# A change to a kernel

A Trainium2 kernel in raw Bass. Each change is traced through the code before it is run; then its result is given, and at the end why.

## The inputs

From the reference program:

~~~python
D_MODEL = 1024
BATCH = 1
SEQ = 512
DEPTH = 1
DEC_BATCH = 8
DEC_SEQ = 8
PAST_LEN = 2048
PAGE_SIZE = 128
D_MIX = D_MODEL
A_HEADS = 4
A_DK = 128
A_DV = 128
A_WIDTH = A_HEADS * A_DV
B_HEADS = 8
B_DH = 64
B_WIDTH = B_HEADS * B_DH
IDX_HEADS = 16
IDX_DIM = 64
TOPK_MAX = 256
ROPE_THETA = 500000.0
B_ROT = B_DH // 4
IDX_ROT = IDX_DIM // 4
HGRN_CHUNK = 64
Q_BLOCK = 128
LN_EPS = 1e-5
ALPHA = (2.0 * DEPTH) ** 0.25
BETA = (8.0 * DEPTH) ** -0.25
IN_WIDTHS = (A_HEADS * A_DK, A_HEADS * A_DK, A_WIDTH, A_WIDTH,
             B_WIDTH, B_WIDTH, B_WIDTH, B_WIDTH,
             IDX_HEADS * IDX_DIM, IDX_DIM, IDX_HEADS)
IN_OFFSETS = tuple(sum(IN_WIDTHS[: i + 1]) for i in range(len(IN_WIDTHS) - 1))
D_IN = sum(IN_WIDTHS)
kernel_name = "hymba_hgrn2_dsa_deepnorm_step"
_drawn_inputs = setup_inputs
def setup_inputs(seed: int = 0) -> dict:
    key = jax.random.key(seed)
    ks = jax.random.split(key, 16)
    n_pages = PAST_LEN // PAGE_SIZE
    n_used = DEC_BATCH * n_pages
    n_pool = (n_used * 5) // 4
    f32 = jnp.float32
    nrm = lambda k, shape, s: s * jax.random.normal(k, shape, f32)
    page_table = jax.random.permutation(ks[0], n_pool)[:n_used].reshape(DEC_BATCH, n_pages).astype(jnp.int32)
    return {
        "x_prompt": nrm(ks[1], (BATCH, SEQ, D_MODEL), 1.0),
        "x_sample": nrm(ks[2], (DEC_BATCH, DEC_SEQ, D_MODEL), 1.0),
        "cache_k": nrm(ks[3], (n_pool, DEPTH, PAGE_SIZE, B_HEADS, B_DH), 1.0),
        "cache_v": nrm(ks[4], (n_pool, DEPTH, PAGE_SIZE, B_HEADS, B_DH), 1.0),
        "cache_kidx": nrm(ks[5], (n_pool, DEPTH, PAGE_SIZE, IDX_DIM), 1.0),
        "state_hgrn": nrm(ks[6], (DEPTH, DEC_BATCH, A_HEADS, A_DK, A_DV), 0.5),
        "page_table": page_table,
        "w_in": nrm(ks[7], (DEPTH, D_MODEL, D_IN), D_MODEL ** -0.5),
        "hgrn_lb_logits": nrm(ks[8], (DEPTH + 1, A_HEADS * A_DK), 0.5),
        "hgrn_norm_g": 1.0 + nrm(ks[9], (DEPTH, A_DV), 0.02),
        "idx_norm_g": 1.0 + nrm(ks[10], (DEPTH, IDX_DIM), 0.02),
        "idx_norm_b": nrm(ks[11], (DEPTH, IDX_DIM), 0.02),
        "w_out": nrm(ks[12], (DEPTH, D_MIX, D_MODEL), BETA * D_MIX ** -0.5),
        "ln_g": 1.0 + nrm(ks[13], (DEPTH, D_MODEL), 0.02),
        "ln_b": nrm(ks[14], (DEPTH, D_MODEL), 0.02),
    }
def setup_inputs(seed=0):
    import zlib
    import numpy as np
    out = dict(_drawn_inputs(seed))
    spreads = {}
    factors = {'cache_k': 3.409,
     'cache_v': 2.709,
     'cache_kidx': 2.885,
     'hgrn_norm_g': 23.886,
     'idx_norm_b': 2.765,
     'ln_g': 7.447,
     'ln_b': 7.844}
    for name, (base, spread) in spreads.items():
        noise = np.random.default_rng([zlib.crc32(name.encode()), seed]).standard_normal(out[name].shape)
        drawn = base * np.exp(spread * noise) if base else spread * noise
        out[name] = __import__('jax').numpy.asarray(drawn.astype(out[name].dtype))
    for name, factor in factors.items():
        out[name] = (out[name] * factor).astype(out[name].dtype)
    return out
~~~

## The kernel

This version passes the check below. Parts that the changes do not touch are left out, as marked.

~~~python
from contextlib import ExitStack
import numpy as np
import concourse.bass as bass
from concourse import mybir
ALU = mybir.AluOpType
ACT = mybir.ActivationFunctionType
F32 = mybir.dt.float32
BF16 = mybir.dt.bfloat16
I32 = mybir.dt.int32
U8 = mybir.dt.uint8
AX = mybir.AxisListType
P = 128
D = 1024
SEQ = 512
NSEQ, NNEW = 8, 8
NS = NSEQ * NNEW
TOK = SEQ + NS
NT = SEQ // P
KC = D // P
HA = 4
HB, DH = 8, 64
HI = 16
PAGE, NPG = 128, 16
PAST = PAGE * NPG
W2 = HB * DH
LS = PAST + NS
# ... lines 27 to 31 left out
ROT = 8
# ... lines 33 to 35 left out
CH = 64
# ... lines 37 to 42 left out
    half = ROT
# ... lines 44 to 60 left out
    pick = np.zeros((NS, NSEQ, 4, 32), np.float32)
# ... lines 62 to 78 left out
class Tally:
    def __init__(self, eng, sem, n=0):
        self.eng, self.sem, self.n = eng, sem, n
    def add(self, ins):
        ins.then_inc(self.sem, 1)
        self.n = self.n + 1
    def wait(self):
        self.eng.wait_ge(self.sem, self.n)
    def link(self, ins):
        self.add(ins)
        self.wait()
def hybrid_step(nc, x_prompt, x_sample, cache_k, cache_v, cache_kidx, state_hgrn, page_table,
# ... lines 91 to 98 left out
    with ExitStack() as ctx:
        def sb(name, shape, dt=F32):
            return ctx.enter_context(nc.sbuf_tensor(name, shape, dt))
        def sem(name):
            return ctx.enter_context(nc.semaphore(name))
        def sems(name, n):
            return [sem(f"{name}{i}") for i in range(n)]
        ident = sb("ident", [P, P])
# ... lines 107 to 109 left out
        pick = sb("pick", [NS, NSEQ * P], BF16)
        sameq = sb("sameq", [P, NS])
        runs = sb("runs", [P, HA * (TOK // NNEW + 2 * (SEQ // 16))])
# ... lines 113 to 119 left out
        kT = late[:, 0:4 * TOK].rearrange("p (c n) -> p c n", c=4)
        qT = late[:, 4 * TOK:8 * TOK].rearrange("p (c n) -> p c n", c=4)
# ... lines 122 to 124 left out
        v_tok = sb("v_tok", [P, NT + 1, W2])
        bias_s = sb("bias_s", [NS, LS], BF16)
# ... lines 127 to 129 left out
        ARENA = 25600
        arena = sb("arena", [P, ARENA])
        at = [0]
        def carve(n):
            a = at[0]
            at[0] += n
            assert at[0] <= ARENA, at[0]
            return arena[:, a:a + n]
        psum = ctx.enter_context(nc.psum_tensor("banks", [P, 8, 512], F32))
        at[0] = 0
        qi_tok = carve((NT + 1) * D).rearrange("p (t n) -> p t n", n=D)
        k_tok = qi_tok[:, :, 0:W2]
        q_tok = qi_tok[:, :, W2:D]
# ... lines 143 to 162 left out
        SCORES = at[0]
        S = carve(LS)[0:NS]
# ... lines 165 to 184 left out
        roped = sem("roped")
        wrep_ok = sem("wrep_ok")
# ... lines 187 to 193 stand in the diff
        kw, kw_out = sem("kw"), sem("kw_out")
        wseq_ok, rel, relu_ok, comb, rel_n, relun_ok, comb_n = (sem("wseq_ok"), sem("rel"), sem("relu_ok"), sem("comb"),
# ... lines 196 to 207 left out
        GB_, IA_, GA_ = 6, 7, 8
# ... lines 209 to 211 left out
        RB = 3
# ... lines 213 to 220 left out
        SLOT = {x: n for n, x in enumerate(ORDER)}
        FIRST_TILE = {g: [x for x in ORDER if x[0] == g][0] for g in range(1, GB_)}
# ... lines 223 to 231 stand in the diff
        aT = carve((NT + 1) * D).rearrange("p (t n) -> p t n", n=D)
        osb = carve(NSEQ * P).rearrange("p (s n) -> p s n", n=P)
        KEEP2 = at[0]
        qa, ky = aF[:, 0:HA], aF[:, HA:2 * HA]
# ... lines 236 to 268 stand in the diff
        FEATURES = [4, 5, 6, 7, 0, 1, 2, 3]
        BY_TOKEN = {g: [(g, t, h) for t in range(NT) for h in range(2)] + [(g, NT, 0)] for g in (GB_, IA_)}
        UNITS = (BY_TOKEN[GB_][2:] + [("f", i, h) for i in FEATURES[:4] for h in range(2)] + BY_TOKEN[IA_]
                 + [("f", i, h) for i in FEATURES[4:] for h in range(2)])
        assert len(UNITS) == NG
        FILLS = ([(GB_, t) for t in range(NT + 1)] + [("f", i, h) for i in FEATURES[:4] for h in range(2)]
                 + [(IA_, t) for t in range(NT + 1)] + [("f", i, h) for i in FEATURES[4:] for h in range(2)]
                 + [(GA_, t) for t in range(NT + 1)])
        FILL_NO = {x: n for n, x in enumerate(FILLS)}
        def q_no(n):
            return 5 * (n // 4) + n % 4
        def page_loads(e, cache, buf, arrived, n):
            for i in range(4):
                pg = e.value_load(pages[0:1, 4 * n + i:4 * n + i + 1], min_val=0, max_val=NPAGES - 1)
                e.dma_start(buf[n % 2][:, i, :],
                            cache[bass.ds(pg, 1), 0].rearrange("a p h d -> p (a h d)")).then_inc(arrived[n % 2], 16)
# ... lines 285 to 384 left out
        with nc.Block() as block:
            @block.sync
            def _(sp):
                sp.dma_start(pages[:], page_table.rearrange("s g -> (s g)").rearrange("(a n) -> a n", a=1)).then_inc(pages_in, 16)
                load_x_half(sp, 0, range(NT + 1))
                sp.dma_start(gki[:, 0, :], idx_norm_g.partition_broadcast(P)).then_inc(ki_par_in, 16)
                sp.dma_start(gki[:, 1, :], idx_norm_b.partition_broadcast(P)).then_inc(ki_par_in, 16)
                sp.dma_start(rope[:], c_rope).then_inc(ki_par_in, 16)
                for dst, src in ((sameq, c_sameq), (own, c_own), (pick_f, c_pick), (tri, c_tri)):
                    sp.dma_start(dst[:], src).then_inc(const_in, 16)
                for a in range(2):
                    for h in range(HA):
                        sp.dma_start(lbl[:, a, h:h + 1], hgrn_lb_logits[a, h * P:(h + 1) * P].unsqueeze(1)).then_inc(lb_in, 16)
# ... lines 398 to 406 stand in the diff
                sp.wait_ge(v_free, NG)
                sp.dma_start(seqcols, c_seqcols).then_inc(par_in, 16)
                sp.wait_ge(o_ok, NSEQ)
                def load_x(t):
                    sp.dma_start(xr[t % 2][0:ROWS[t]], xp_rows[t] if t < NT else xs_rows).then_inc(xr_in[t % 2], 16)
                load_x(0)
                load_x(1)
                sp.wait_ge(fill, len(FILLS))
                for c in range(2):
                    sp.dma_start(wo[c], wo_rows[:, 4 * c:4 * c + 4]).then_inc(wo_in, 16)
                sp.wait_ge(ke_ok, len(UPDATES))
                sp.dma_start(lng, ln_g.partition_broadcast(P)).then_inc(ln_in, 16)
                sp.dma_start(lnb, ln_b.partition_broadcast(P)).then_inc(ln_in, 16)
                sp.wait_ge(lpv, NA)
                sp.dma_start(s0, state_hgrn[0].rearrange("s h k v -> k s h v")).then_inc(s0_in, 16)
                sp.wait_ge(st_ok, HA * NC)
# ... lines 423 to 463 left out
            def _(pe):
# ... lines 465 to 530 left out
                def combine(s):
                    pe.wait_ge(relu_ok, 4 * s + 4)
                    for k in range(4):
                        mm = pe.matmul(psum[32 * k:32 * k + 32, CB + s // 4, :], w_seq[:, s, :],
                                       relu_s[s % 2][:, k * 512:(k + 1) * 512], start=(s % 4 == 0), stop=(s % 4 == 3),
                                       skip_group_check=True)
# ... lines 537 to 547 left out
                for s in range(NSEQ):
                    mm = pe.matmul(psum[:, TB, s * NNEW:(s + 1) * NNEW], qis[0:DH, s].rearrange("p h q -> p (h q)"),
                                   kiT[0:DH, SEQ + s * NNEW:SEQ + (s + 1) * NNEW], start=True, stop=True,
                                   skip_group_check=True)
# ... lines 552 to 555 left out
                def turn_queries(g, t):
                    if t == QT0:
                        pe.wait_ge(s_ok, 9)
                        pe.wait_ge(roped, ROPED_QI)
# ... lines 560 to 575 left out
                def turn(x, bank):
# ... lines 577 to 583 stand in the diff
                                          ident[0:ROWS[t], 0:ROWS[t]])
                    mm.then_inc(tr2, 1)
                def relevance_and_turns(g, t):
                    turns = TURN_AT[t] if g == 5 else []
                    for x in turns[0:1]:
                        turn(x, RB)
                    prompt_relevance(g, t)
                    for x in turns[1:2]:
                        turn(x, RB)
                pe.wait_ge(relu_ok, 4 * NSEQ)
# ... lines 594 to 632 stand in the diff
                    if n:
                        pe.wait_ge(p_ev, q_no(n - 1) + 1)
                    for i in range(4):
                        mm = pe.transpose(psum[:, PTB, i * P:(i + 1) * P], probs[n % 2][:, i * P:(i + 1) * P], ident[:])
                    mm.then_inc(p_tr, 1)
                def values(n):
                    s, g = n // 4, n % 4
                    pe.wait_ge(p_ev, q_no(n) + 1)
                    pe.wait_ge(v_in[n % 2], 64 * (n // 2) + 64)
                    if g == 0 and s:
                        pe.wait_ge(o_ok, s)
                    for i in range(4):
                        for j in range(4):
                            mm = pe.matmul(psum[32 * j:32 * j + 16, OB, g * P:(g + 1) * P],
                                           pT[n % 2][:, i * P + 32 * j:i * P + 32 * j + 16],
                                           v_buf[n % 2][:, i, j * P:(j + 1) * P], start=(i == 0), stop=(i == 3),
                                           skip_group_check=True)
# ... lines 650 to 661 stand in the diff
                    if chunks[0] == 0:
                        pe.wait_ge(wf_in[m % 2], 16 * (m // 2) + 16)
                        pe.wait_ge(fill_ev, n)
                    for c in chunks:
                        mm = pe.matmul(psum[:, FB, 0:HALF], w_f[m % 2][:, c, :], xT[:, c, half * HALF:(half + 1) * HALF],
                                       start=(c == 0), stop=(c == KC - 1), skip_group_check=True)
# ... lines 668 to 683 left out
                def unit(n, part):
# ... lines 685 to 687 left out
                    elif i == NT:
# ... lines 689 to 692 left out
                pe.wait_ge(proj_ev, max(n for n in range(len(ORDER)) if n % PB == FB) + 1)
# ... lines 694 to 706 stand in the diff
                    if n:
                        turn_probs(n - 1)
# ... lines 709 to 733 stand in the diff
                    if n >= 2:
                        pe.wait_ge(lv_ev, n - 1)
                    if n == 0:
                        pe.wait_ge(fill_ev, FILL_NO[GA_, 1] + 1)
# ... lines 738 to 745 left out
                    for h in range(HA):
                        for a in range(2 if c < NT else 1):
                            c0 = c * P + a * CH
                            mm = pe.matmul(psum[a * CH:(a + 1) * CH, 1 + n % 2, h * CH:(h + 1) * CH], kk[:, h, c0:c0 + CH],
                                           qq[:, h, c0:c0 + CH], start=True, stop=True, skip_group_check=True)
                    mm.then_inc(lv, 1)
# ... lines 752 to 759 stand in the diff
                    r = DH * (h % 2)
                    pe.matmul(psum[:, 3 + a % 2, 0:(b + 1) * P], qT[r:r + DH, h // 2, b * P:(b + 1) * P],
                              kT[r:r + DH, h // 2, 0:(b + 1) * P], start=True, stop=True).then_inc(lg, 1)
# ... lines 763 to 779 left out
                def turn_back(n, piece, r, width):
                    if n >= 2:
                        pe.wait_ge(turned_ev, n - 1)
                    for c in range(4):
                        src = piece(c)
# ... lines 785 to 824 left out
                def within_chunks(t):
# ... lines 826 to 829 left out
                    for h in range(HA):
                        for a in range(2):
                            r, out = chunk_out(t, a)
                            mm = pe.matmul(out[:, h * P:(h + 1) * P], sc[r, t, h * CH:(h + 1) * CH],
                                           ia[r, t, h * P:(h + 1) * P], start=(h == 0), stop=(t == 0 and a == 0),
                                           skip_group_check=True)
                def from_before(t):
                    for a in range(2):
# ... lines 838 to 842 left out
                        for h in range(HA):
                            mm = pe.matmul(out[:, h * P:(h + 1) * P], qE[:, h, cc * CH:(cc + 1) * CH],
                                           states[(cc - 1) % 2][:, h * P:(h + 1) * P], start=False, stop=True,
                                           skip_group_check=True)
# ... lines 847 to 943 left out
            def turned_out(e, copy, done, x, bank):
                dst, t = (kT, qT)[x[0] == "q"], x[1]
                e.wait_ge(tr2, TURN_NO[x] + 1)
                copy(dst[:, :, t * P:t * P + ROWS[t]],
                     psum[:, bank, :].rearrange("p (c n) -> p c n", c=4)[:, :, 0:ROWS[t]]).then_inc(done, 1)
# ... lines 949 to 976 left out
            def _(act):
# ... lines 978 to 999 left out
                for a in range(2):
                    ins = queries_apart(nc.scalar.copy, 1, a)
# ... lines 1002 to 1064 left out
                def filled(x, bank=FB):
                    n = FILL_NO[x]
                    act.wait_ge(fill, n + 1)
                    if x[0] == "f":
                        _, i, h = x
                        nc.scalar.copy(aF[:, i, h * HALF:(h + 1) * HALF], psum[:, bank, 0:HALF]).then_inc(fill_ev, 1)
                        return
                    g, t = x
                    dest = {GB_: gB, IA_: ia, GA_: ga}[g]
                    if t < NT:
                        nc.scalar.copy(dest[:, t, :], psum[:, bank, :]).then_inc(fill_ev, 1)
                        return
                    for a in range(2):
                        ins = nc.scalar.copy(dest[0:NS, t, a * 256:(a + 1) * 256], psum[a * NS:a * NS + NS, bank, 0:256])
                        if a == 0:
                            ins.then_inc(act_own, 1)
                    halves_out[0] += 1
# ... lines 1082 to 1111 stand in the diff
                for n in range(NG + 1):
                    if n:
# ... lines 1114 to 1122 stand in the diff
                            m = FEATURES.index(i)
                            if h == 1 and m + 2 < len(FEATURES):
                                load_wf(m + 2)
                        elif h == 1 or i == NT:
# ... lines 1127 to 1141 stand in the diff
                    if a >= 2:
                        act.wait_ge(ltr, a - 1)
                        act.wait_ge(lout, a - 3) if a >= 4 else None
                    w = (b + 1) * P
                    nc.scalar.activation(prb[a % 2][:, 0:w], lgt[a % 2][:, 0:w], ACT.Exp, bias=nm4[:, a % 4:a % 4 + 1],
                                         scale=-1.0, accum_out=rs4[:, a % 4:a % 4 + 1]).then_inc(lex, 1)
                def probs_out(a):
                    act.wait_ge(ltr, a + 1)
                    if a >= 2:
                        act.wait_ge(lpv, a - 1)
                    w = (a % NT + 1) * P
                    nc.scalar.copy(prT[a % 2][:, 0:w], psum[:, 5 + a % 2, 0:w]).then_inc(ltr_ev, 1)
                def keys_back(t):
                    act.wait_ge(turned, t + 1)
                    nc.scalar.copy(kdT[0:ROWS[t], t, :], psum[0:ROWS[t], t % 2, :]).then_inc(turned_ev, 1)
# ... lines 1157 to 1218 left out
            def _(dve):
# ... lines 1220 to 1251 left out
                for a, op in ((0, ALU.mult), (1, ALU.add)):
                    ins = nc.vector.tensor_tensor(kin, kin, gki[:, a, :].unsqueeze(1).to_broadcast([P, NT + 1, DH]), op)
# ... lines 1254 to 1258 left out
                def both(cols, view):
                    for h in range(2):
                        ins = nc.vector.tensor_copy(cols(h), view)
# ... lines 1262 to 1293 left out
                nc.vector.tensor_tensor(S[:, PAST:], S[:, PAST:], own[:, 1, :], ALU.add).then_inc(topk, 1)
# ... lines 1295 to 1302 left out
                dve.wait_ge(topk, 2 * (TOPK_S // 8) + 1)
# ... lines 1304 to 1336 stand in the diff
                    me.link(nc.vector.tensor_tensor_reduce(scaled[a], cexp[a], sums[a], 1.0, 0.0, ALU.mult, ALU.add,
                                                           total[a]))
                    me.link(nc.vector.reciprocal(rtotal[a], total[a]))
                    me.add(nc.vector.tensor_scalar(cexp[a], cexp[a], rtotal[a], None, ALU.mult))
                def gather_out(s):
                    share = cexp[s % 2]
                    me.wait()
                    dve.wait_ge(v_free, 4 * s + 4)
                    dve.wait_ge(pv, s + 1)
                    me.link(nc.vector.tensor_scalar(acc, psum[:, OB, 0:P], share[:, 0:1], None, ALU.mult))
                    for g in (1, 2, 3):
                        me.link(nc.vector.scalar_tensor_tensor(acc, psum[:, OB, g * P:(g + 1) * P], share[:, g:g + 1],
                                                               acc, ALU.mult, ALU.add))
                    nc.vector.scalar_tensor_tensor(osb[:, s, :], psum[:, MB, M_O], share[:, 4:5],
                                                   acc, ALU.mult, ALU.add).then_inc(o_ok, 1)
                def lower_bound():
                    dve.wait_ge(lb_ok, 2)
                    me.link(nc.vector.tensor_tensor(lbc, lbt[:, 0], lbt[:, 1], ALU.add))
# ... lines 1355 to 1375 stand in the diff
                    if k == 0:
                        dve.wait_ge(sp_ok, 3)
                    dve.wait_ge(topk, base + max(k - 2, 0))
                    if step % 2 == 0:
                        nc.vector.max(best[:, b, :], SP[b]).then_inc(topk, 1)
                    else:
                        nc.vector.match_replace(SP[b], best[:, b, :], SP[b], TAKEN).then_inc(topk, 1)
# ... lines 1383 to 1410 stand in the diff
                    if more:
# ... lines 1412 to 1414 left out
                        strike(3 * n + 2)
                    if n == NG // 2:
                        lower_bound()
                def prompt_bias():
                    dve.wait_ge(topk, base + 3 * NG)
# ... lines 1420 to 1422 left out
                    me.wait()
# ... lines 1424 to 1426 left out
                    me.wait()
# ... lines 1428 to 1431 left out
                def input_key():
                    dve.wait_ge(sig_ok, 2)
                    for h in range(HA):
                        ins = nc.vector.tensor_scalar(ky[:, h], ky[:, h], lbc[:, h:h + 1], None, ALU.mult)
# ... lines 1436 to 1452 left out
                def decay_by(l, c):
                    left, right = chunk_runs(l, c)
                    keys, queries = chunk(kE, l, c)[0], chunk(qE, l, c)[1]
# ... lines 1456 to 1462 left out
                def scores_out(n):
                    l, c = JOBS[n]
                    dve.wait_ge(lv, n + 1)
                    if c < NT:
                        out, mask, src = sc[:, c], levels[:, l], psum[:, 1 + n % 2, 0:HA * CH]
                    else:
                        out = sc_n.rearrange("p (h n) -> p h n", h=HA)
                        mask = levels[0:NS, l].rearrange("p (h n) -> p h n", h=HA)
                        src = psum[0:NS, 1 + n % 2, 0:HA * NS].rearrange("p (h n) -> p h n", h=HA)
# ... lines 1472 to 1510 left out
                def new_state(c):
# ... lines 1512 to 1514 left out
                    for h in range(HA):
                        old, st = (states[(c + a) % 2][:, h * P:(h + 1) * P] for a in (1, 0))
                        src = psum[:, 4 + c % 2, h * P:(h + 1) * P]
# ... lines 1518 to 1566 left out
                def decode_gate(a):
                    dve.wait_ge(turned_ev, 2 * (NT + 1))
                    dve.wait_ge(os_tr, a + 1)
                    for h in range(2):
# ... lines 1571 to 1574 left out
                        ins = nc.vector.tensor_tensor(g, src, g, ALU.mult)
# ... lines 1576 to 1634 left out
            def _(pool):
# ... lines 1636 to 1669 left out
                for t in [NT] + list(range(QT0, NT)):
                    r = ROWS[t]
                    pool.wait_ge(proj_ev, SLOT[2, t] + 1)
                    pool.wait_ge(roped, n)
# ... lines 1674 to 1678 left out
                def weigh(g, t):
                    for m in indexer_jobs(g, t):
                        b, h = m // HI + 1, m % HI
                        src = relu_p[:, m % 4, 0:(b + 1) * P]
                        pool.wait_ge(weighed, m + 1)
                        if h == 0:
                            nc.gpsimd.tensor_copy(SP[b], src).then_inc(pacc, 1)
                        else:
                            pool.wait_ge(pacc, m)
                            nc.gpsimd.tensor_tensor(SP[b], SP[b], src, ALU.add).then_inc(pacc, 1)
                        if h == HI - 1:
                            d = SP[b][:, b * P:]
# ... lines 1691 to 1696 stand in the diff
                        r = ROWS[t]
                        pool.wait_ge(proj_ev, SLOT[g, t] + 1)
                        if g in (4, 5):
                            pool.wait_ge(roped, n)
# ... lines 1701 to 1704 left out
                    if out_p is not None:
                        pool.wait_ge(roped, n)
# ... lines 1707 to 1709 left out
                assert NSTORE[0] == STORES
                pool.wait_ge(ofseq_in, 16)
# ... lines 1712 to 1717 stand in the diff
                pool.wait_ge(v_free, NG)
# ... lines 1719 to 1765 left out
    for i, shape in enumerate(_OUTS):
# ... lines 1767 to 1770 left out
~~~

## The check

Each version is built for the chip and then run in the instruction-level simulator with its race detector on. The run must end, and the outputs must be finite and agree with the reference within bounds. A version can fail by a data race, a semaphore race, a deadlock, NaN or inf, wrong values, a read of memory that it has not written, or a refusal by the build. The simulator fills memory that was never written with NaN and refuses most reads of bytes that still belong to an earlier tile.

## Change 1, to the kernel above

~~~diff
--- before.py
+++ after.py
@@ -187,7 +187,7 @@
         tr, tr_ev = sem("tr"), sem("tr_ev")
         qi_tr, qi_tr_ev = sem("qi_tr"), sem("qi_tr_ev")
         qs_tr, qs_dve, qs_act = sem("qs_tr"), sem("qs_dve"), sem("qs_act")
-        tr2, tr2_act, tr2_dve = sem("tr2"), sem("tr2_act"), sem("tr2_dve")
+        tr2, tr2_act = sem("tr2"), sem("tr2_act")
         bias_ok, sp_ok = sem("bias_ok"), sem("sp_ok")
         kidx_in, kidx_tr, kidx_ev = sems("kidx_in", NSEQ), sem("kidx_tr"), sem("kidx_ev")
         table_in, rows_ok, wk_in = sem("table_in"), sem("rows_ok"), sem("wk_in")
@@ -223,9 +223,9 @@
         LAST_TILE = {g: [x for x in ORDER if x[0] == g][-1] for g in range(1, GB_)}
         ROPED_QI = 1 + 1 + NT - QT0
         ROPED_Q = {t: ROPED_QI + NT + 1 + (SLOT[5, t] - SLOT[5, NT]) + 1 for t in range(NT + 1)}
-        TURNS = [("k", 0), ("k", 1), ("q", NT), ("k", 2), ("k", 3), ("k", NT)] + [("q", t) for t in range(NT)]
+        TURNS = [("k", t) for t in range(NT)] + [("q", t) for t in range(NT)]
         TURN_NO = {x: n for n, x in enumerate(TURNS)}
-        TURN_AT = {NT: TURNS[0:1], 0: TURNS[1:2], 1: TURNS[2:4], 2: TURNS[4:5], 3: TURNS[5:6]}
+        TURN_AT = {NT: TURNS[0:1], 0: TURNS[1:2], 1: TURNS[2:3], 2: TURNS[3:4], 3: []}
         STORES = 3 * (NT + 1) * 16
         at[0] = 0
         aF = carve(8 * TOK).rearrange("p (c n) -> p c n", c=8)
@@ -236,33 +236,40 @@
         ia, ga = aT[:, :, 0:W2], aT[:, :, W2:D]
         probs = [carve(512) for _ in range(2)]
         pT = [carve(512) for _ in range(2)]
-        probs_n, pT_n, acc = carve(P), carve(P), carve(P)
+        probs_n, pT_n, acc = carve(NS), carve(P)[0:NS], carve(P)
         assert at[0] <= LOADED
         at[0] = LOADED
         k_buf = [carve(4 * W2).rearrange("p (g n) -> p g n", n=W2) for _ in range(2)]
         w_f = [carve(KC * P).rearrange("p (c n) -> p c n", c=KC) for _ in range(2)]
-        qbd = carve(NSEQ * P)
+        q32 = carve(2 * W2)
         assert at[0] <= SCORES
         at[0] = SCORES
         v_buf = [carve(4 * W2).rearrange("p (g n) -> p g n", n=W2) for _ in range(2)]
+        qbd = [carve(4 * 4 * 16) for _ in range(2)]
+        qst = arena[:, 23040:23040 + 2 * W2]
+        assert qst.shape == q32.shape and SCORES + LS + NS <= 23040
+        knew = runs[0:NS, 0:W2]
+        knew_v = knew.rearrange("p (b c) -> p b c", c=32)
         seq = [small[:, a:a + 32] for a in (0, 160)]
         nmx, sums, cexp = ([v[:, a:a + 5] for v in seq] for a in (0, 5, 10))
         nmax, total, rtotal = ([v[:, a:a + 1] for v in seq] for a in (15, 16, 17))
         scaled = [v[:, 18:23] for v in seq]
-        qbd_v = qbd.rearrange("p (s j n) -> p s j n", s=NSEQ, j=4)
+        qbd_v = [v.rearrange("p (j e n) -> p j e n", j=4, e=4) for v in qbd]
         spare = wbuf[:, 1].rearrange("p c n -> p (c n)")
-        kg = [spare[:, b * 2048:(b + 1) * 2048].rearrange("p (j n) -> p j n", j=4) for b in range(2)]
+        kg = [spare[:, b * 2048:(b + 1) * 2048] for b in range(2)]
+        kg_v = [v.rearrange("p (i b c) -> p i b c", i=4, c=32) for v in kg]
         k_in, v_in = sems("k_in", 2), sems("v_in", 2)
         v_free = sem("v_free")
         wf_in, fill, fill_ev = sems("wf_in", 2), sem("fill"), sem("fill_ev")
         sig_ok = sem("sig_ok")
-        kg_tr, kg_dve, kg_act = sem("kg_tr"), sem("kg_dve"), sem("kg_act")
+        kg_ok, new_in, q_zero, turned_new = sem("kg_ok"), sem("new_in"), sem("q_zero"), sem("turned_new")
         qk, mx, ex = sem("qk"), sem("mx"), sem("ex")
         p_tr, p_ev, pv = sem("p_tr"), sem("p_ev"), sem("pv")
         nm_ok, c_ok, o_ok = sem("nm_ok"), sem("c_ok"), sem("o_ok")
         qbd_ok, banks_ok = sem("qbd_ok"), sem("banks_ok")
-        FB, KB0, SB0, PTB, OB, MB = 0, 1, 3, 5, 6, 7
-        M_S, M_O, M_P = slice(64, 128), slice(128, 256), slice(256, 384)
+        FB, LB, PTB, OB, MB = 0, 1, 5, 6, 7
+        M_O, M_P = slice(128, 256), slice(256, 384)
+        scores, scores_new = psum[:, LB:LB + 4, 0:P], psum[:, LB:LB + 2, P:P + 32]
         NPAGES = cache_k.shape[0]
         HALF = TOK // 2
         NG = 4 * NSEQ
@@ -398,9 +405,15 @@
                 sp.dma_start(gn[:], hgrn_norm_g.partition_broadcast(P)).then_inc(gn_in, 16)
                 sp.wait_ge(pages_in, 32)
                 sp.wait_ge(comb, NSEQ)
-                for n in range(NG):
-                    if n >= 2:
-                        sp.wait_ge(kg_tr, 4 * (n - 1))
+                page_loads(sp, cache_k, k_buf, k_in, 0)
+                page_loads(sp, cache_k, k_buf, k_in, 1)
+                sp.wait_ge(roped, ROPED_Q[NT])
+                for t in range(2):
+                    for a in range(4):
+                        sp.dma_start(qst[32 * a:32 * a + 32, t * W2:(t + 1) * W2],
+                                     q_tok[32 * t:32 * t + 32, NT, :]).then_inc(new_in, 16)
+                for n in range(2, NG):
+                    sp.wait_ge(kg_ok, 2 * (n - 1))
                     page_loads(sp, cache_k, k_buf, k_in, n)
                 sp.wait_ge(qk, 5 * NSEQ)
                 sp.dma_start(levels_f, c_levels.rearrange("p (l n) -> p l n", l=NLEV)).then_inc(lev_in, 16)
@@ -577,7 +590,7 @@
                     n = TURN_NO[x]
                     src, t = (k_tok, q_tok)[x[0] == "q"], x[1]
                     pe.wait_ge(roped, ROPED_Q[t] if x[0] == "q" else ROPED_QI + t + 1)
-                    pe.wait_ge(tr2_act, min(n, 6))
+                    pe.wait_ge(tr2_act, min(n, NT))
                     for c in range(4):
                         mm = pe.transpose(psum[:, bank, c * P:c * P + ROWS[t]],
                                           src[0:ROWS[t], t, c * P:(c + 1) * P],
@@ -594,39 +607,35 @@
                 pe_project(pe, LATER)
                 pe_project(pe, tiles(3, 0, NT + 1), turn_queries)
                 pe_project(pe, late_tiles(), relevance_and_turns)
-                def turn_keys(n, half):
-                    if half == 0:
-                        pe.wait_ge(k_in[n % 2], 64 * (n // 2) + 64)
-                    for j in (2 * half, 2 * half + 1):
-                        pe.wait_ge((kg_dve, kg_act)[j % 2], 2 * n + j // 2)
-                        for i in range(4):
-                            mm = pe.transpose(psum[:, KB0 + j % 2, i * P:(i + 1) * P],
-                                              k_buf[n % 2][:, i, j * P:(j + 1) * P], ident[:])
-                        mm.then_inc(kg_tr, 1)
-                def queries(s, j):
-                    return qbd[:, s * P + 32 * j:s * P + 32 * j + 32]
                 def logits(n):
                     s, g = n // 4, n % 4
-                    pe.wait_ge(kg_dve, 2 * n + 2)
-                    pe.wait_ge(kg_act, 2 * n + 2)
-                    if n >= 2:
-                        pe.wait_ge(ex, q_no(n - 2) + 1)
-                    bank = psum[:, SB0 + n % 2, :]
-                    pe.matmul(bank, pick[:, s * P:(s + 1) * P], bias_s[:, g * 512:(g + 1) * 512], start=True, stop=False,
-                              skip_group_check=True)
-                    for j in range(4):
-                        mm = pe.matmul(bank[32 * j:32 * j + 32, :], queries(s, j), kg[n % 2][:, j, :],
-                                       start=False, stop=(j == 3), skip_group_check=True)
+                    if n:
+                        pe.wait_ge(ex, q_no(n - 1) + 1 + (g == 0))
+                    if g == 0:
+                        pe.wait_ge(qbd_ok, 2 * s + 2)
+                    masks = bias_s[:, g * 512:(g + 1) * 512].rearrange("p (i a c) -> p a i c", i=4, a=4)
+                    for a in (2, 3, 0, 1):
+                        pe.matmul(psum[:, LB + a, 0:P], pick[:, s * P:(s + 1) * P], masks[:, a], start=True, stop=False,
+                                  skip_group_check=True)
+                    pe.wait_ge(kg_ok, 2 * n + 2)
+                    for e in range(4):
+                        for a in range(4):
+                            r = slice(32 * a, 32 * a + 32)
+                            for j in range(4):
+                                mm = pe.matmul(psum[32 * j:32 * j + 16, LB + a, 0:P], qbd_v[s % 2][r, j, e],
+                                               kg_v[n % 2][r, :, 4 * j + e, :], start=False, stop=(e == 3),
+                                               skip_group_check=True)
                     mm.then_inc(qk, 1)
                 def logits_new(s):
-                    bank = psum[:, MB, M_S]
-                    if s:
-                        pe.wait_ge(o_ok, s)
-                    pe.matmul(bank, pick[:, s * P:(s + 1) * P], bias_s[:, PAST:LS], start=True, stop=False,
-                              skip_group_check=True)
-                    for j in range(4):
-                        mm = pe.matmul(bank[32 * j:32 * j + 32, :], queries(s, j), kT[:, j, SEQ:TOK],
-                                       start=False, stop=(j == 3), skip_group_check=True)
+                    for a in range(2):
+                        pe.matmul(scores_new[:, a], pick[:, s * P:(s + 1) * P], bias_s[:, PAST + 32 * a:PAST + 32 * a + 32],
+                                  start=True, stop=False, skip_group_check=True)
+                    for e in range(4):
+                        for a in range(2):
+                            r = slice(32 * a, 32 * a + 32)
+                            for j in range(4):
+                                mm = pe.matmul(scores_new[32 * j:32 * j + 16, a], qbd_v[s % 2][r, j, e],
+                                               knew_v[r, 4 * j + e, :], start=False, stop=(e == 3), skip_group_check=True)
                     mm.then_inc(qk, 1)
                 def turn_probs(n):
                     pe.wait_ge(ex, q_no(n) + 1)
@@ -650,12 +659,14 @@
                     mm.then_inc(v_free, 1)
                 def turn_probs_new(s):
                     pe.wait_ge(ex, 5 * s + 5)
-                    pe.transpose(psum[:, MB, M_P], probs_n, ident[:]).then_inc(p_tr, 1)
+                    if s:
+                        pe.wait_ge(o_ok, s)
+                    pe.transpose(psum[0:NS, MB, M_P], probs_n, ident[:]).then_inc(p_tr, 1)
                 def values_new(s):
                     pe.wait_ge(p_ev, 5 * s + 5)
                     for j in range(4):
                         mm = pe.matmul(psum[32 * j:32 * j + 16, MB, M_O], pT_n[:, 32 * j:32 * j + 16],
-                                       v_tok[:, NT, j * P:(j + 1) * P], start=True, stop=True, skip_group_check=True)
+                                       v_tok[0:NS, NT, j * P:(j + 1) * P], start=True, stop=True, skip_group_check=True)
                     mm.then_inc(pv, 1)
                 def feature_half(i, half, chunks):
                     n, m = FILL_NO["f", i, half], FEATURES.index(i)
@@ -694,13 +705,12 @@
                 token_tile(GB_, 0, everything)
                 pe.wait_ge(prelu, 3 * HI)
                 for t in range(NT):
-                    turn(("q", t), SB0 + 1 + t)
+                    turn(("q", t), RB + 1 + t)
                 pe.wait_ge(proj_ev, len(ORDER))
                 pe.wait_ge(bias_ok, 1)
                 for n in range(NG + 1):
                     last = n == NG
                     if not last:
-                        turn_keys(n, 0)
                         unit(n, 0)
                     else:
                         token_tile(GA_, 0, everything[:4])
@@ -709,25 +719,24 @@
                     if n and n % 4 == 0:
                         turn_probs_new(n // 4 - 1)
                     if not last:
-                        turn_keys(n, 1)
                         unit(n, 1)
                     else:
                         token_tile(GA_, 0, everything[4:])
                     if n == 1:
-                        pe.wait_ge(banks_ok, 4)
+                        pe.wait_ge(banks_ok, 2)
                     if n:
                         values(n - 1)
                     if n and n % 4 == 0:
                         values_new(n // 4 - 1)
                     if not last:
                         if n == 0:
-                            pe.wait_ge(qbd_ok, 2)
-                            pe.wait_ge(tr2_act, 8)
+                            pe.wait_ge(tr2_act, len(TURNS))
                         logits(n)
                         if n % 4 == 3:
+                            if n == 3:
+                                pe.wait_ge(turned_new, 2)
                             logits_new(n // 4)
-                pe.wait_ge(kg_dve, 2 * NG)
-                pe.wait_ge(kg_act, 2 * NG)
+                pe.wait_ge(ex, 5 * NSEQ)
                 token_tile(GA_, 1, everything, 1, 0)
                 def level_job(n):
                     l, c = JOBS[n]
@@ -752,8 +761,6 @@
                 def prompt_logits(a):
                     h, b = a // NT, a % NT
                     if a == 0:
-                        pe.wait_ge(tr2_dve, 2)
-                        pe.wait_ge(ex, 5 * NSEQ)
                         pe.wait_ge(o_ok, NSEQ)
                     if a >= 2:
                         pe.wait_ge(lmax, a - 1)
@@ -1082,30 +1089,45 @@
                     act.wait_ge(act_own, halves_out[0])
                     ins.then_inc(fill_ev, 1)
                 filled((GB_, 0))
-                for t in range(2):
-                    turned_out(act, nc.scalar.copy, tr2_act, ("q", t), SB0 + 1 + t)
-                def keys_out(n, j):
-                    act.wait_ge(kg_tr, 4 * n + j + 1)
-                    if j == 1 and n >= 2:
-                        act.wait_ge(qk, q_no(n - 2) + 1)
-                    nc.scalar.copy(kg[n % 2][:, j, :], psum[:, KB0 + 1, :]).then_inc(kg_act, 1)
+                for t in range(NT):
+                    turned_out(act, nc.scalar.copy, tr2_act, ("q", t), RB + 1 + t)
+                def decode_queries(s):
+                    src = q32.rearrange("p (t j h e c) -> p t h j e c", t=2, j=4, h=2, e=2)
+                    if s >= 2:
+                        act.wait_ge(qk, 5 * (s - 1))
+                    for h in range(2):
+                        nc.scalar.copy(qbd_v[s % 2][:, :, 2 * h:2 * h + 2, NNEW * h:NNEW * h + NNEW],
+                                       src[:, s // 4, h, :, :, s % 4 * NNEW:(s % 4 + 1) * NNEW]).then_inc(qbd_ok, 1)
                 def exponential(n):
                     s, g = n // 4, n % 4
                     act.wait_ge(mx, q_no(n) + 1)
                     if n >= 2:
                         act.wait_ge(p_tr, q_no(n - 2) + 1)
-                    nc.scalar.activation(probs[n % 2], psum[:, SB0 + n % 2, :], ACT.Exp, bias=nmx[s % 2][:, g:g + 1],
+                    nc.scalar.activation(probs[n % 2].rearrange("p (i a c) -> p a i c", i=4, a=4),
+                                         scores.rearrange("p a (i c) -> p a i c", i=4), ACT.Exp, bias=nmx[s % 2][:, g:g + 1],
                                          accum_out=sums[s % 2][:, g:g + 1]).then_inc(ex, 1)
                 def exponential_new(s):
                     act.wait_ge(mx, 5 * s + 5)
                     if s:
                         act.wait_ge(p_tr, 5 * s)
-                    else:
-                        act.wait_ge(banks_ok, 4)
-                    nc.scalar.activation(probs_n[:, 0:NS], psum[:, MB, M_S], ACT.Exp, bias=nmx[s % 2][:, 4:5],
+                    nc.scalar.activation(probs_n.rearrange("p (a c) -> p a c", a=2), scores_new, ACT.Exp, bias=nmx[s % 2][:, 4:5],
                                          accum_out=sums[s % 2][:, 4:5]).then_inc(ex, 1)
                     act.wait_ge(nm_ok, s + 1)
                     nc.scalar.activation(cexp[s % 2], nmx[s % 2], ACT.Exp, bias=nmax[s % 2], scale=-1.0).then_inc(c_ok, 1)
+                def probs_out(n):
+                    act.wait_ge(p_tr, q_no(n) + 1)
+                    if n >= 2:
+                        act.wait_ge(v_free, n - 1)
+                    nc.scalar.copy(pT[n % 2], psum[:, PTB, :]).then_inc(p_ev, 1)
+                def probs_new_out(s):
+                    act.wait_ge(p_tr, 5 * s + 5)
+                    if s:
+                        act.wait_ge(pv, s)
+                    nc.scalar.copy(pT_n, psum[0:NS, MB, M_P]).then_inc(p_ev, 1)
+                act.wait_ge(q_zero, 1)
+                act.wait_ge(turned_new, 1)
+                decode_queries(0)
+                decode_queries(1)
                 act.wait_ge(pacc, 3 * HI)
                 act.wait_ge(stored, STORES)
                 act.wait_ge(tr2, len(TURNS))
@@ -1114,9 +1136,13 @@
                         exponential(n - 1)
                     if n and n % 4 == 0:
                         exponential_new(n // 4 - 1)
+                    if n:
+                        probs_out(n - 1)
+                    if n and n % 4 == 0:
+                        probs_new_out(n // 4 - 1)
+                    if n % 4 == 0 and 4 < n < NG:
+                        decode_queries(n // 4)
                     if n < NG:
-                        keys_out(n, 1)
-                        keys_out(n, 3)
                         kind, i, h = UNITS[n]
                         if kind == "f":
                             filled((kind, i, h))
@@ -1127,15 +1153,15 @@
                             filled((kind, i))
                             if i == NT:
                                 load_w(act, kind + 1)
-                act.wait_ge(kg_tr, 4 * NG)
+                act.wait_ge(kg_ok, 2 * NG)
                 nc.scalar.activation(fg, ky, ACT.Sigmoid).then_inc(sig_ok, 1)
                 act.wait_ge(sig_ok, 1)
                 nc.scalar.activation(ky, ky, ACT.Sigmoid, scale=-1.0).then_inc(sig_ok, 1)
                 filled((GA_, 0), 0)
                 nc.scalar.activation(qa, qa, ACT.Silu).then_inc(q_ok, 1)
-                filled((GA_, 1), 1)
                 nc.scalar.activation(gB[:, 0:NT], gB[:, 0:NT], ACT.Silu).then_inc(gb_ok, 1)
                 nc.scalar.activation(gB[0:NS, NT], gB[0:NS, NT], ACT.Silu).then_inc(gb_ok, 1)
+                filled((GA_, 1), 1)
                 def prompt_exponential(a):
                     b = a % NT
                     act.wait_ge(lmax, a + 1)
@@ -1304,33 +1330,24 @@
                 me.add(nc.vector.tensor_scalar(bias_s[:, 0:PAST], S[:, 0:PAST], 0.9 * TAKEN, MASKED, ALU.is_gt, ALU.mult))
                 me.link(nc.vector.tensor_scalar(newbias, S[:, PAST:], 0.9 * TAKEN, MASKED, ALU.is_gt, ALU.mult))
                 nc.vector.tensor_tensor(bias_s[:, PAST:], newbias, own[:, 2, :], ALU.add).then_inc(bias_ok, 1)
-                def keys_out(n, j):
-                    dve.wait_ge(kg_tr, 4 * n + j + 1)
-                    if j == 0 and n >= 2:
-                        dve.wait_ge(qk, q_no(n - 2) + 1)
-                    nc.vector.tensor_copy(kg[n % 2][:, j, :], psum[:, KB0, :]).then_inc(kg_dve, 1)
+                def turn_keys(n, half):
+                    if half == 0:
+                        dve.wait_ge(k_in[n % 2], 64 * (n // 2) + 64)
+                        if n >= 2:
+                            dve.wait_ge(qk, q_no(n - 2) + 1)
+                    w = slice(1024 * half, 1024 * half + 1024)
+                    nc.vector.transpose(kg[n % 2][:, w], k_buf[n % 2].rearrange("p g n -> p (g n)")[:, w]).then_inc(kg_ok, 1)
                 def negmax(n):
                     s, g = n // 4, n % 4
-                    dve.wait_ge(qk, q_no(n) + 1)
+                    dve.wait_ge(qk, q_no(n) + 1 + (g == 3))
                     if g == 0 and s >= 2:
                         dve.wait_ge(c_ok, s - 1)
-                    nc.vector.tensor_reduce(nmx[s % 2][:, g:g + 1], psum[:, SB0 + n % 2, :], AX.X, ALU.max,
-                                            negate=True).then_inc(mx, 1)
+                    nc.vector.tensor_reduce(nmx[s % 2][:, g:g + 1], scores, AX.XY, ALU.max, negate=True).then_inc(mx, 1)
                 def negmax_new(s):
                     dve.wait_ge(qk, 5 * s + 5)
-                    nc.vector.tensor_reduce(nmx[s % 2][:, 4:5], psum[:, MB, M_S], AX.X, ALU.max, negate=True).then_inc(mx, 1)
+                    nc.vector.tensor_reduce(nmx[s % 2][:, 4:5], scores_new, AX.XY, ALU.max, negate=True).then_inc(mx, 1)
                     dve.wait_ge(mx, 5 * s + 5)
                     nc.vector.tensor_reduce(nmax[s % 2], nmx[s % 2], AX.X, ALU.min).then_inc(nm_ok, 1)
-                def probs_out(n):
-                    dve.wait_ge(p_tr, q_no(n) + 1)
-                    if n >= 2:
-                        dve.wait_ge(v_free, n - 1)
-                    nc.vector.tensor_copy(pT[n % 2], psum[:, PTB, :]).then_inc(p_ev, 1)
-                def probs_new_out(s):
-                    dve.wait_ge(p_tr, 5 * s + 5)
-                    if s:
-                        dve.wait_ge(pv, s)
-                    nc.vector.tensor_copy(pT_n, psum[:, MB, M_P]).then_inc(p_ev, 1)
                 def shares(s):
                     a = s % 2
                     dve.wait_ge(c_ok, s + 1)
@@ -1355,21 +1372,15 @@
                     me.link(nc.vector.reciprocal(lbc, lbc))
                     me.link(nc.vector.tensor_tensor(lb, lbt[:, 0], lbc, ALU.mult))
                     me.link(nc.vector.tensor_scalar(lbc, lb, -1.0, 1.0, ALU.mult, ALU.add))
-                def decode_queries():
-                    me.link(nc.vector.memset(qbd, 0.0))
-                    dve.wait_ge(tr2_act, TURN_NO["q", NT] + 1)
-                    for h in range(2):
-                        nc.vector.tensor_copy(
-                            qbd_v[DH * h:DH * h + DH, :, :, NNEW * h:NNEW * h + NNEW],
-                            qT[DH * h:DH * h + DH, :, SEQ:TOK].rearrange("p j (s q) -> p s j q", s=NSEQ)).then_inc(qbd_ok, 1)
-                def rest_of_queries():
-                    for t in (2, 3):
-                        turned_out(dve, nc.vector.tensor_copy, tr2_dve, ("q", t), SB0 + 1 + t)
-                    dve.wait_ge(tr2_dve, 2)
+                def new_queries():
+                    dve.wait_ge(new_in, 8 * 16)
+                    nc.vector.transpose(q32, qst).then_inc(turned_new, 1)
+                def new_keys():
+                    nc.vector.transpose(knew, k_tok[0:NS, NT, :]).then_inc(turned_new, 1)
+                def clear_banks():
+                    dve.wait_ge(tr2_act, len(TURNS))
                     nc.vector.memset(psum[:, OB, :], 0.0).then_inc(banks_ok, 1)
                     nc.vector.memset(psum[:, MB, :], 0.0).then_inc(banks_ok, 1)
-                    nc.vector.memset(probs_n, 0.0).then_inc(banks_ok, 1)
-                    nc.vector.memset(v_tok[NS:P, NT, :], 0.0).then_inc(banks_ok, 1)
                 base = 2 * (TOPK_S // 8) + 1
                 def strike(k):
                     b, step = k % 3 + 1, k // 3
@@ -1383,28 +1394,20 @@
                 dve.wait_ge(pacc, 3 * HI)
                 dve.wait_ge(roped, ROPED_Q[NT - 1])
                 dve.wait_ge(stored, STORES)
+                new_queries()
                 for n in range(NG + 1):
                     s, g = n // 4, n % 4
                     more = n < NG
-                    apart = g == 1 and s > 0
                     if more:
-                        keys_out(n, 0)
+                        turn_keys(n, 0)
+                        turn_keys(n, 1)
                     if n == 0:
-                        decode_queries()
-                    if apart:
+                        new_keys()
+                        clear_banks()
+                    if g == 1 and s > 0:
                         gather_out(s - 1)
-                    elif more:
+                    if more:
                         strike(3 * n)
-                    if n:
-                        probs_out(n - 1)
-                    if g == 0 and s:
-                        probs_new_out(s - 1)
-                    if more:
-                        keys_out(n, 2)
-                        if apart:
-                            strike(3 * n)
-                        if n == 0:
-                            rest_of_queries()
                         strike(3 * n + 1)
                     if g == 0 and s:
                         shares(s - 1)
@@ -1691,6 +1694,12 @@
                             pool.wait_ge(pacc, m + 1)
                             me.link(nc.gpsimd.tensor_tensor(d, d, tri[:, 0, :], ALU.mult))
                             nc.gpsimd.tensor_tensor(d, d, tri[:, 1, :], ALU.add).then_inc(sp_ok, 1)
+                for a in range(2):
+                    ins = nc.gpsimd.memset(qbd[a], 0.0)
+                    if a == 0:
+                        me.add(ins)
+                me.wait()
+                ins.then_inc(q_zero, 1)
                 pool.wait_ge(const_in, NCONST)
                 for g, view in ((3, v_tok), (4, k_tok), (5, q_tok)):
                     for t in [x[1] for x in ORDER if x[0] == g]:
@@ -1712,6 +1721,8 @@
                 pool.wait_ge(gn_in, 16)
                 pool.wait_ge(bias_ok, 1)
                 for m in range(NG):
+                    if m == 1:
+                        pool.wait_ge(turned_new, 1)
                     if m >= 2:
                         pool.wait_ge(v_free, m - 1)
                     page_loads(pool, cache_v, v_buf, v_in, m)
~~~

### Trace

1. Hunks in order.
- Semaphores: `tr2_dve` dropped.
- `TURNS`/`TURN_AT`: 8 turns, no `("k", NT)` or `("q", NT)`.
- Layout: `probs_n` and `pT_n` shrink; `q32` replaces the old `qbd`. `qbd` becomes two 256-word buffers after `v_buf`. `qst` sits at arena 23040, `knew` in `runs`. `kg_v` is added, new semaphores are added, and `LB` banks 1..4 hold `scores` and `scores_new`.
- sync: two page loads first, 8 DMAs to `qst`, then `kg_ok` pacing.
- PE: `turn_keys` removed; `logits` and `logits_new` become 32-row tiles; new-probability turns and end-of-loop waits change.
- ACT: `decode_queries`, both `probs_out` functions, 4 turned queries, moved `filled((GA_, 1), 1)`.
- DVE: block transposes, XY reductions, `new_queries`, `new_keys`, `clear_banks`.
- Pool: `memset` of `qbd`, and a wait on `turned_new` at m==1.

2. Space. KEEP2 = 4608 + 5120 + 1024 = 10752. Then `probs`, `pT`, `probs_n`, `pT_n` and `acc` add 1024 + 1024 + 64 + 128 + 128, so LOADED >= 13120. From LOADED come 4096 + 2048 + 1024 = 7168 words, so SCORES >= 20288. The assert gives SCORES <= 23040 - 2176 = 20864. `v_buf[0]` ends at most at 22912, below `qst`. `v_buf[1]` overlaps `qst` (23040..24064), and `pool.wait_ge(turned_new, 1)` guards its load. `qbd` starts at 24384 or above, clear of `qst`, and ends at most at 25472 < 25600. Other early users of that top region lie in lines 165 to 184, left out.

3. Do the query bytes line up? `qst[32a+c, t*512+32b+r]` holds token 32t+c, for every a. The 32×32 block transpose (the Trainium skill, VectorE page, gives this block form) yields `q32[32a+r, t*512+32b+c]`. Block b = 4j+2h+e. `decode_queries` writes [P,4,2,8] at e-slots 2h..2h+1 and columns 8h..8h+7 from token column 8*(s%4), t = s//4. For s=5: t=1, columns 8..15, tokens 40..47. Correct. Other slots are zeroed by Pool, and ACT waits `q_zero`. The second memset carries `q_zero`; each Q7 core takes instructions in order, so its completion covers the first.

4. Keys. `kg[32a+r, 512i+32b+c]` is key 128i+32a+c, dimension 32b+r. `kg_v[r, :, 4j+e, :]` is [32,4,32], 128 columns (i,c). The mask view `p (i a c) -> p a i c` gives the same (i,c) order at fixed a. Exp writes back through the same view, so `probs` returns to natural key order. For new keys, `knew` has rows 0..63, a in 0,1, and masks at PAST+32a. `runs` has 4*(72+64) = 544 words, enough for 512. Values agree.

5. Do accumulation bits survive? Each pick matmul starts its bank over all 128 partitions. The M=16 matmuls then add at 0:P. `scores_new` starts clear the bits of banks 1 and 2, but only after all e=3 matmuls of `logits(n)` were issued; data is untouched. The next `logits` starts afresh. Row tile a writes only bank LB+a. The K=64 picks are separated from the a=2,3 tiles by the order (2,3,0,1) and by 8 matmuls. The skill warns about different row tiles in one bank; matmuls complete in order, and the pick's bank is left several instructions earlier.

6. Bank handover. First `logits(0)` uses banks 1..4; `tr2_act >= 8` shows ACT has read banks 4..7, and `prelu` covers the relevance bank. `clear_banks` also waits 8 before writing banks 6 and 7, and PE waits `banks_ok >= 2` at n=1. At n=1 PE waits ex >= 1; at n=4, ex >= 5, which includes the new part; at n=31, q_no(30)+1 = 37. Every reader is finished before overwriting.

7. Readers of bank 1 at g==3. `negmax(3)` waits qk >= 5, so PE has finished `logits_new(0)`. Its mx increment (4) releases ACT's `exponential(3)` over banks 1..4, while DVE may run `negmax_new(0)` over banks 1 and 2. Does anything order them? `exponential(3)` waits mx >= 4; `negmax_new` waits qk >= 5. Nothing does. The Trainium skill's PSUM page counts reads against reads as a collision on silicon. Both are reads of disjoint columns, so no value is lost in a memory-order sense; whether the detector reports read pairs is not shown. This stays open as a risk.

8. Key buffers. sync reloads `k_buf[0]` at n=2 after kg_ok >= 2. DVE rewrites `kg[0]` at n=2 after qk >= 1, and `kg[1]` at n=31 after q_no(29)+1 = 37. `kg` lives in `wbuf[:, 1]`; the removed `kg_tr` wait had placed its first write behind PE. Now `roped >= ROPED_Q[NT - 1]` implies the last query tile was projected before DVE starts, and DVE also waits `pacc`. The exact weight slot map is left out.

9. `k_tok[NT]` at words 4096..4608 lies under feature 7 of `aF`, filled at n=13 and 14. `new_keys` runs at n=0, and PE waits turned_new >= 2 at n=3 before qk reaches 5, which ACT reaches through mx. `q_tok[NT]` is consumed by the DMAs, and new_in >= 128 equals 8*16. `knew` is rewritten only by later DVE work after all qk waits.

10. Deadlock at n=3,4,5. PE issues `logits(3)` and the new part, qk=5. DVE gives mx 4 and 5 and nm_ok 1. ACT gives ex 4 and 5, then c_ok. PE turns both, p_tr=5; ACT's `probs_out(3)` and `probs_new_out(0)` give p_ev=5, then values and pv=1. DVE `gather_out(0)` at n=5 gives o_ok=1, needed by `values(4)` in the same trip; DVE first needs qk >= 4 for `turn_keys(5)`. `decode_queries(2)` at n=8 needs qk >= 5, and PE then needs qbd_ok >= 6 = 3*2. `turn_probs_new(7)` needs o_ok 7, met at n=29. No cycle.

11. Names. ACT's second `probs_out(a)` is defined after the loop, so the loop binds the first. `values_new` now uses 64 rows on both operands, so the dropped memsets of `probs_n` and of the `v_tok` tail have no reader left. `filled((GA_, 1), 1)` moves behind two Silu calls on `gB`, and level job 0 still waits for its fill_ev. PE waits ex >= 40 before writing bank 1. The fg sigmoid waits kg_ok >= 64, the last reader of `k_buf`.

12. Forecast: index maps, counts and handovers close. The riskiest new overlap is the read pair in banks 1 and 2 of step 7, which changes no value if read pairs are not reported. The riskiest new write, `v_buf[1]` over `qst`, is closed by `pool.wait_ge(turned_new, 1)`. A pass is more likely than not, with a bank conflict the main alternative.

Verdict before the run: it passes the check (chance of passing: 63 in 100).

### Result

The version failed with a data race.

~~~text
PsumBankConflict: PSUM bank conflict (core 0): Activation READ(banks) and the earlier DVE READ(banks) both use PSUM bank 1, partitions 0-31, and nothing orders them: the earlier instruction is DVE instruction #222 and engine Activation is only synchronized with DVE instructions through #221.
Prior Instruction I-8725 : DVE TensorReduce wait:S[qk]>=5 out=[dt.float32@small_set+4:[[192, 128], [1, 1]]] in=[dt.float32@banks_set+640:[[4096, 128], [512, 2], [1, 32]]] op=AluOpType.max axis=AxisListType.XY negate=True  update:S[mx]++1
Current Instruction I-7903 : ACT Activation wait:S[p_tr]>=2 out=[dt.float32@arena_set+11264:[[25600, 128], [32, 4], [128, 4], [1, 32]], dt.float32@small_set+8:[[192, 128], [1, 1]]] in=[dt.float32@banks_set+512:[[4096, 128], [512, 4], [1, 128]], dt.float32@small_set+3:[[192, 128], [1, 1]], 1, 0] func=ActivationFunctionType.Exp  update:S[ex]++1
~~~

## Trying a fix

Step 7 found this. The current Activation waits `p_tr` >= 2, so it is `exponential(3)`, reading banks 1 to 4; the prior TensorReduce waits `qk` >= 5 and reads only banks 1 and 2, so it is `negmax_new(0)`. The exponential must also wait for that fifth `mx` count.

~~~diff
--- before.py
+++ after.py
@@ -1101,5 +1101,5 @@
                 def exponential(n):
                     s, g = n // 4, n % 4
-                    act.wait_ge(mx, q_no(n) + 1)
+                    act.wait_ge(mx, q_no(n) + 1 + (g == 3))
                     if n >= 2:
                         act.wait_ge(p_tr, q_no(n - 2) + 1)
~~~

For g == 3 the wait becomes `mx` >= 5s + 5, reached only after `negmax_new(s)` has read banks 1 and 2. That reduction needs `qk` >= 5s + 5 and no `ex` count, so no cycle should form; its call likely follows `negmax(n)` in a left-out line. For other g, `logits` holds back the next reduction until `ex` rises. The main risk is a fault in the later trips or the prompt part that this stop hid. Chance of passing: 80 in 100.

The patched version passed the check.

The pass bears out that the fault was gone once `exponential(4s + 3)` waited for `negmax_new(s)`; it says nothing of a chip, on which the patched version was not run. The patch cures the fault and keeps the change whole, giving up only the overlap of those two reads. The forecast guessed where `negmax_new` is called, in a left-out line; the run ended, so no deadlock arose.

## Why change 1 failed

The deciding rule stands in the Trainium skill's PSUM page: two engines may not access one bank and quadrant together, even to read disjoint columns. The page measured ScalarE reads against VectorE reads as `PSUM_COLLISION`, mostly with wrong data, so a chip would be harmed when they overlap. Before the change `M_S` lay in bank 7 and `exponential(3)` read bank 4, so the same waits sufficed.

The trace in hindsight. Step 7 found the exact pair and showed that nothing orders it, then left it as a risk. One claim there misleads: "so no value is lost in a memory-order sense" does not hold on a chip, where the PSUM page reports wrong data for colliding reads even at disjoint columns. That rule covers reads against reads, so the unordered pair had to be counted as a fault of the kernel whatever the detector reports. Step 12 repeated the error by resting the pass on read pairs going unreported.

Step 6 miscounted: q_no(30) is 37, so `logits(31)` waits ex >= 38, not 37. Its conclusion stands.

Step 5 leaned partly on in-order completion to keep row tiles apart. That alone does not exclude overlapping writes. The runs do not show how the gap of eight matmuls fares on a chip.

To carry over. When a change moves a PSUM region into banks that another engine uses, check every pair of accesses from different engines to one bank and 32-partition quadrant, reads against reads included. Require the waits to order each pair, directly or through other engines, even when the columns are disjoint.
